# Redistribution of SBUF tile slots across the pools of the fused conformer step, with a DRAM spill of the conv outputs and a reopened accumulation group in the Strassen products

A Trainium2 kernel in Tile, reviewed for correctness before it was run.

## The reference

~~~python
import jax, jax.numpy as jnp
from jax import lax
import numpy as np
D_MODEL = 2048
BATCH = 1
SEQ = 512
DEPTH = 1
DEC_BATCH = 1
DEC_SEQ = 64
PAST_LEN = 1024
CHUNK = 64
N_LEFT_CHUNKS = 8
ATT_WIN = N_LEFT_CHUNKS * CHUNK
CONV_W = 31
D_CONV = D_MODEL // 2
HEAD_DIM = 128
N_ATT_HEADS = 4
D_ATT = N_ATT_HEADS * HEAD_DIM
N_MEM_HEADS = 4
D_MEM = N_MEM_HEADS * HEAD_DIM
N_MEM = 256
REL_CLIP = 128
D_MIX = D_CONV + D_ATT + D_MEM
IN_WIDTHS = (D_CONV, D_CONV, D_CONV, D_ATT, D_ATT, D_ATT, D_ATT, D_MEM, D_MEM)
D_IN = sum(IN_WIDTHS)
ALPHA = (2 * DEPTH) ** 0.25
BETA = (8 * DEPTH) ** -0.25
LN_EPS = 1e-5
kernel_name = "hymba_streaming_conformer_step"
def layer_norm(x, g, b):
    xf = x.astype(jnp.float32)
    mu = jnp.mean(xf, axis=-1, keepdims=True)
    var = jnp.mean(jnp.square(xf - mu), axis=-1, keepdims=True)
    return ((xf - mu) * lax.rsqrt(var + LN_EPS) * g.astype(jnp.float32) + b.astype(jnp.float32)).astype(x.dtype)
def split_in_proj(h):
    idx = [int(s) for s in np.cumsum(IN_WIDTHS)[:-1]]
    return jnp.split(h, idx, axis=-1)
def conv_branch(a, b, left, conv_w, conv_b, ln_g, ln_b, w_pw):
    u = a * jax.nn.sigmoid(b)
    up = jnp.concatenate([left.astype(u.dtype), u], axis=1)
    y = lax.conv_general_dilated(up, conv_w[:, None, :].astype(u.dtype), window_strides=(1,), padding='VALID',
                                 dimension_numbers=('NWC', 'WIO', 'NWC'), feature_group_count=D_CONV)
    y = layer_norm(y + conv_b, ln_g, ln_b)
    y = jax.nn.silu(y) @ w_pw
    return y, up[:, -(CONV_W - 1):]
def rel_position_bias(table, q_pos, k_pos):
    d = jnp.clip(q_pos[:, None] - k_pos[None, :], -REL_CLIP, REL_CLIP) + REL_CLIP
    return table[:, d].astype(jnp.float32)
def chunk_attention_prompt(q, k, v, table):
    B, T, H, Dh = q.shape
    nc = T // CHUNK
    qc = q.reshape(B, nc, CHUNK, H, Dh)
    pad = jnp.zeros((B, ATT_WIN, H, Dh), k.dtype)
    kp = jnp.concatenate([pad, k], axis=1).reshape(B, nc + N_LEFT_CHUNKS, CHUNK, H, Dh)
    vp = jnp.concatenate([pad, v], axis=1).reshape(B, nc + N_LEFT_CHUNKS, CHUNK, H, Dh)
    kb = jnp.concatenate([kp[:, i:i + nc] for i in range(N_LEFT_CHUNKS + 1)], axis=2)
    vb = jnp.concatenate([vp[:, i:i + nc] for i in range(N_LEFT_CHUNKS + 1)], axis=2)
    band = ATT_WIN + CHUNK
    bias = rel_position_bias(table, jnp.arange(CHUNK) + ATT_WIN, jnp.arange(band))
    valid = (jnp.arange(nc)[:, None] * CHUNK + jnp.arange(band)[None, :]) >= ATT_WIN
    s = jnp.einsum('bcqhd,bckhd->bchqk', qc, kb, preferred_element_type=jnp.float32) * (HEAD_DIM ** -0.5)
    s = jnp.where(valid[None, :, None, None, :], s + bias[None, None], -1e30)
    p = jax.nn.softmax(s, axis=-1)
    o = jnp.einsum('bchqk,bckhd->bcqhd', p.astype(v.dtype), vb)
    return o.reshape(B, T, H * Dh)
def chunk_attention_sample(q, k, v, k_cache, v_cache, table):
    B, T, H, Dh = q.shape
    L = k_cache.shape[1]
    kk = jnp.concatenate([k_cache.astype(k.dtype), k], axis=1)
    vv = jnp.concatenate([v_cache.astype(v.dtype), v], axis=1)
    bias = rel_position_bias(table, jnp.arange(T), jnp.arange(L + T) - L)
    s = jnp.einsum('bqhd,bkhd->bhqk', q, kk, preferred_element_type=jnp.float32) * (HEAD_DIM ** -0.5)
    p = jax.nn.softmax(s + bias[None], axis=-1)
    o = jnp.einsum('bhqk,bkhd->bqhd', p.astype(vv.dtype), vv)
    return o.reshape(B, T, H * Dh)
def memory_attention(q, mk, mv):
    B, T, H, Dh = q.shape
    s = jnp.einsum('bthd,bnhd->bhtn', q, mk.astype(q.dtype), preferred_element_type=jnp.float32) * (HEAD_DIM ** -0.5)
    p = jax.nn.softmax(s, axis=-1)
    o = jnp.einsum('bhtn,bnhd->bthd', p.astype(q.dtype), mv.astype(q.dtype))
    return o.reshape(B, T, H * Dh)
def layer_step(x, mk, mv, conv_left, k_cache, v_cache, w_in, conv_w, conv_b, conv_ln_g, conv_ln_b,
               w_pw, rel_table, w_out, ln_g, ln_b):
    B, T, _ = x.shape
    ca, cb, cg, q, k, v, ag, mq, mg = split_in_proj(x @ w_in)
    conv_out, conv_state = conv_branch(ca, cb, conv_left, conv_w, conv_b, conv_ln_g, conv_ln_b, w_pw)
    q = q.reshape(B, T, N_ATT_HEADS, HEAD_DIM)
    k = k.reshape(B, T, N_ATT_HEADS, HEAD_DIM)
    v = v.reshape(B, T, N_ATT_HEADS, HEAD_DIM)
    if k_cache is None:
        att = chunk_attention_prompt(q, k, v, rel_table)
    else:
        att = chunk_attention_sample(q, k, v, k_cache, v_cache, rel_table)
    mem = memory_attention(mq.reshape(B, T, N_MEM_HEADS, HEAD_DIM), mk, mv)
    mix = jnp.concatenate([conv_out * jax.nn.silu(cg), att * jax.nn.silu(ag), mem * jax.nn.silu(mg)], axis=-1)
    y = layer_norm(ALPHA * x + mix @ w_out, ln_g, ln_b)
    return y, conv_state, k, v
def setup_inputs(seed: int = 0) -> dict:
    key = jax.random.key(seed)
    ks = jax.random.split(key, 20)
    att_cache = min(ATT_WIN, PAST_LEN)
    def nrm(k, shape, s):
        return jax.random.normal(k, shape, jnp.float32) * s
    return {
        "x_prompt": nrm(ks[0], (BATCH, SEQ, D_MODEL), 1.0),
        "x_sample": nrm(ks[1], (DEC_BATCH, DEC_SEQ, D_MODEL), 1.0),
        "mem_prompt": nrm(ks[2], (BATCH, N_MEM, D_MODEL), 1.0),
        "cache_conv": nrm(ks[3], (DEPTH, DEC_BATCH, CONV_W - 1, D_CONV), 0.5),
        "cache_att_k": nrm(ks[4], (DEPTH, DEC_BATCH, att_cache, N_ATT_HEADS, HEAD_DIM), 1.0),
        "cache_att_v": nrm(ks[5], (DEPTH, DEC_BATCH, att_cache, N_ATT_HEADS, HEAD_DIM), 1.0),
        "cache_mem_k": nrm(ks[6], (DEPTH, DEC_BATCH, N_MEM, N_MEM_HEADS, HEAD_DIM), 1.0),
        "cache_mem_v": nrm(ks[7], (DEPTH, DEC_BATCH, N_MEM, N_MEM_HEADS, HEAD_DIM), 1.0),
        "w_in": nrm(ks[8], (DEPTH, D_MODEL, D_IN), D_MODEL ** -0.5),
        "conv_w": nrm(ks[9], (DEPTH, CONV_W, D_CONV), CONV_W ** -0.5),
        "conv_b": nrm(ks[10], (DEPTH, D_CONV), 0.02),
        "conv_ln_g": 1.0 + nrm(ks[11], (DEPTH, D_CONV), 0.05),
        "conv_ln_b": nrm(ks[12], (DEPTH, D_CONV), 0.02),
        "w_pw": nrm(ks[13], (DEPTH, D_CONV, D_CONV), D_CONV ** -0.5),
        "rel_table": nrm(ks[14], (DEPTH, N_ATT_HEADS, 2 * REL_CLIP + 1), 0.1),
        "w_mem_kv": nrm(ks[15], (DEPTH, D_MODEL, 2 * D_MEM), D_MODEL ** -0.5),
        "w_out": nrm(ks[16], (DEPTH, D_MIX, D_MODEL), BETA * D_MIX ** -0.5),
        "ln_g": 1.0 + nrm(ks[17], (DEPTH, D_MODEL), 0.05),
        "ln_b": nrm(ks[18], (DEPTH, D_MODEL), 0.02),
    }
def reference(x_prompt, x_sample, mem_prompt, cache_conv, cache_att_k, cache_att_v, cache_mem_k, cache_mem_v,
              w_in, conv_w, conv_b, conv_ln_g, conv_ln_b, w_pw, rel_table, w_mem_kv, w_out, ln_g, ln_b):
    B, T, _ = x_prompt.shape
    n_mem = mem_prompt.shape[1]
    keep = min(ATT_WIN, T)
    xp, xs = x_prompt, x_sample
    conv_p, kp_l, vp_l, mk_l, mv_l = [], [], [], [], []
    conv_s, ks_l, vs_l = [], [], []
    for l in range(DEPTH):
        mk, mv = jnp.split(mem_prompt @ w_mem_kv[l], 2, axis=-1)
        mk = mk.reshape(B, n_mem, N_MEM_HEADS, HEAD_DIM)
        mv = mv.reshape(B, n_mem, N_MEM_HEADS, HEAD_DIM)
        left = jnp.zeros((B, CONV_W - 1, D_CONV), xp.dtype)
        xp, cs, k, v = layer_step(xp, mk, mv, left, None, None, w_in[l], conv_w[l], conv_b[l], conv_ln_g[l],
                                  conv_ln_b[l], w_pw[l], rel_table[l], w_out[l], ln_g[l], ln_b[l])
        conv_p.append(cs)
        kp_l.append(k[:, T - keep:])
        vp_l.append(v[:, T - keep:])
        mk_l.append(mk)
        mv_l.append(mv)
        xs, cs2, k2, v2 = layer_step(xs, cache_mem_k[l], cache_mem_v[l], cache_conv[l], cache_att_k[l],
                                     cache_att_v[l], w_in[l], conv_w[l], conv_b[l], conv_ln_g[l], conv_ln_b[l],
                                     w_pw[l], rel_table[l], w_out[l], ln_g[l], ln_b[l])
        conv_s.append(cs2)
        ks_l.append(k2)
        vs_l.append(v2)
    return (xp, xs, jnp.stack(conv_p), jnp.stack(kp_l), jnp.stack(vp_l), jnp.stack(mk_l), jnp.stack(mv_l),
            jnp.stack(conv_s), jnp.stack(ks_l), jnp.stack(vs_l))
_drawn_inputs = setup_inputs
def setup_inputs(seed=0):
    import zlib
    import numpy as np
    out = dict(_drawn_inputs(seed))
    spreads = {}
    factors = {'cache_att_k': 7.623,
     'cache_att_v': 5.949,
     'cache_mem_k': 4.817,
     'cache_mem_v': 3.848,
     'conv_b': 8.0,
     'conv_ln_g': 7.51,
     'conv_ln_b': 28.857,
     'rel_table': 8.0,
     'ln_b': 2.846}
    for name, (base, spread) in spreads.items():
        noise = np.random.default_rng([zlib.crc32(name.encode()), seed]).standard_normal(out[name].shape)
        drawn = base * np.exp(spread * noise) if base else spread * noise
        out[name] = __import__('jax').numpy.asarray(drawn.astype(out[name].dtype))
    for name, factor in factors.items():
        out[name] = (out[name] * factor).astype(out[name].dtype)
    return out
~~~

## The kernel before

This version deadlocked:

~~~text
DeadlockException: Deadlock detected!
Tile mix_1038_7538 (needed by I-7539, InstTensorCopy from kernel.py::832) is waiting for a slot of tag 't9' of pool 'spool' (bufs=16); all of that tag's slots are held by x_106_505, x_107_508, x_15_113, x_16_116, x_40_198, x_41_201, x_54_261, x_55_264, x_68_324, x_69_327, x_7_91, x_82_387, x_83_390, x_8_97, x_95_448, x_96_451.
Tile pS_573_4369 (needed by I-4392, InstTensorScalarPtr from kernel.py::563) is waiting for a slot of tag 't6' of pool 'spool' (bufs=11); all of that tag's slots are held by acc_563_4304, bias_557_4289, pA_571_4367, pB_572_4368, s1_561_4300, up_514_3900, up_562_4302, vh_457_3443, vh_460_3449, vh_463_3455, vh_466_3461.
Tile wlo_624_4812 (needed by I-4814, InstTensorTensor from kernel.py::146) is waiting for a slot of tag 'w' of pool 'wpool' (bufs=14); all of that tag's slots are held by whi_579_4416, whi_582_4482, whi_596_4570, whi_603_4645, whi_616_4741, whi_623_4811, wlo_580_4417, wlo_583_4483, wlo_597_4571, wlo_604_4646, wlo_617_4742, wraw_598_4574, wraw_605_4649, wraw_618_4745.
If the tiles on a line above must be live at the same time, raise bufs= for their tag or give some of them another tag.
  line 1030, in kernel: with _tile.TileContext(nc) as tc:
~~~

Parts that the change does not touch are left out, as marked.

~~~python
from collections import deque
from contextlib import ExitStack
import concourse.bass as bass
import concourse.tile as tile
from concourse import mybir
from concourse.masks import make_identity
from concourse._compat import with_exitstack
F32 = mybir.dt.float32
F32R = mybir.dt.float32r
AF = mybir.ActivationFunctionType
ALU = mybir.AluOpType
AX = mybir.AxisListType
P = 128
NP_TOK = 512
NS_TOK = 64
NT = NP_TOK + NS_TOK
D = 2048
KD = D // P
H = 4
NMEM = 256
NCB = 8
TAPS = 31
UPW = 30 + NP_TOK + 30 + NS_TOK
ACCW = NP_TOK + 30 + NS_TOK
ALPHA = 2.0 ** 0.25
EPS = 1e-5
SCALE = 128.0 ** -0.5
N6 = 11
N5 = 24
NW = 14
HALF = NT // 2
HP = NP_TOK // 2
HS = NS_TOK // 2
C_CA, C_CB, C_CG, C_Q, C_K, C_V, C_AG, C_MQ, C_MG = (0, 1024, 2048, 3072, 3584, 4096, 4608, 5120, 5632)
OUT_K = list(range(8, 16)) + list(range(0, 8))
TAP_RATE = 6
TAP_RATE_KV = 6
WARM = 8
CONV_PAIRS = [(C_CA + j * P, C_CB + j * P) for j in range(NCB)]
GATE_PAIRS = [(C_CG + j * P, C_CG + (j + 1) * P) for j in range(0, NCB, 2)]
PAIRS = CONV_PAIRS + GATE_PAIRS
AHEAD = 5
# ... lines 43 to 84 left out
def hymba_kernel(ctx: ExitStack, tc: tile.TileContext, wst, xT, memT, xp, xs, kcT, vc, mkcT, mvc, biasx,
# ... lines 86 to 90 left out
    cpool = ctx.enter_context(tc.tile_pool(name="cpool", bufs=1))
    wpool = ctx.enter_context(tc.tile_pool(name="wpool", bufs=4))
    spool = ctx.enter_context(tc.tile_pool(name="spool", bufs=1))
    dpool = ctx.enter_context(tc.tile_pool(name="dpool", bufs=1, space=bass.MemoryType.DRAM))
    ppool = ctx.enter_context(tc.tile_pool(name="ppool", bufs=8, space=bass.MemoryType.PSUM))
# ... lines 96 to 99 left out
    def t6(shape, name, dt=F32):
        return spool.tile(shape, dt, tag="t6", bufs=N6, name=nm(name))
    def t5(shape, name, dt=F32):
        return spool.tile(shape, dt, tag="t5", bufs=N5, name=nm(name))
    def small(shape, name, tag="sm", bufs=16):
        return spool.tile(shape, F32, tag=tag, bufs=bufs, name=nm(name))
    def bank(name):
        return ppool.tile([P, 512], F32, tag="bank", name=nm(name))
    def t9(name):
        return spool.tile([P, 4, HALF], F32R, tag="t9", bufs=KD, name=nm(name))
    def wtile(name, dt=F32):
        return wpool.tile([P, 1024], dt, tag="w", bufs=NW, name=nm(name))
    def dram(shape, name):
        name = nm(name)
        return dpool.tile(shape, F32, tag=name, name=name)
    wraw, whi, wlo, sum3 = {}, {}, {}, {}
    def w_fetch(b):
# ... lines 117 to 119 left out
        return wraw[b]
    def w_load(i):
        if i < len(plan):
            for b in item_blocks(plan[i]):
# ... lines 124 to 174 left out
    def tileA(rhs, nstage, ntaps=0):
        accs = [bank("accA") for _ in range(2)]
        klist = list(range(8, 16)) + list(range(8)) if nstage == 2 else list(range(8))
        for s in range(nstage):
            hi, lo = next_stage()
            for kk in range(8):
# ... lines 181 to 184 left out
                for pi, (mv, stat) in enumerate(((xh, hi), (xl, hi), (xh, lo))):
                    for c, acc in enumerate(accs):
                        nc.tensor.matmul(acc[:, :HALF], stat[:, ws], mv[:, c], start=ki == 0 and pi == 0,
                                         stop=ki == len(klist) - 1 and pi == 2)
            pump(ntaps)
        return accs
    def tileB(lhs, tiles, sample, klist, ntaps=0, before=None, early=False):
        accs = [bank("accB") for _ in tiles]
        sacc = bank("accS") if sample else None
        nk = len(klist)
        for s in range(nk // 2):
            if before:
                before(s)
            hi, lo = next_stage()
            for kk in range(2):
                ki = 2 * s + kk
                k = klist[ki]
                ws = slice(kk * 512, (kk + 1) * 512)
                st, en = ki == 0, ki == nk - 1
                if early and st:
                    for t, acc in zip(tiles, accs):
                        nc.tensor.matmul(acc, lhs(k, t)[0], hi[:, ws], start=True, stop=False)
                    for t, acc in zip(tiles, accs):
                        nc.tensor.matmul(acc, lhs(k, t)[0], lo[:, ws], start=False, stop=False)
                    for t, acc in zip(tiles, accs):
                        nc.tensor.matmul(acc, lhs(k, t)[1], hi[:, ws], start=False, stop=False)
                else:
                    for t, acc in zip(tiles, accs):
                        lh, ll = lhs(k, t)
                        nc.tensor.matmul(acc, lh, hi[:, ws], start=st, stop=False)
                        nc.tensor.matmul(acc, ll, hi[:, ws], start=False, stop=False)
                        nc.tensor.matmul(acc, lh, lo[:, ws], start=False, stop=en)
                if sample:
                    ss = sample(k)
                    nc.tensor.matmul(sacc, ss, hi[:, ws], start=st, stop=False)
                    nc.tensor.matmul(sacc, ss, lo[:, ws], start=False, stop=en)
            pump(ntaps)
        return accs, sacc
    xt = [None] * KD
    xraw = {}
    def load_x(k):
        xraw[k] = t6([P, 2, HALF], "xraw")
        nc.sync.dma_start(xraw[k], xT[:, k])
    def split_x(k, pieces=((0, NT),)):
        xt[k] = t9("x")
        raw = xraw[k].rearrange("p a b -> p (a b)")
        full = xt[k].rearrange("p a b -> p (a b)")
        for c0, c1 in pieces:
            nc.scalar.copy(full[:, c0:c1], raw[:, c0:c1])
        nc.vector.tensor_sub(full[:, NT:], raw, full[:, :NT].bitcast(F32))
    forms = {}
    def token_forms(k):
# ... lines 237 to 243 left out
        hi = t5([P, 2, HALF], "t13h", F32R)
        lo = t5([P, 2, HALF], "t13l", F32R)
        nc.scalar.copy(hi, ta)
        nc.vector.tensor_sub(lo, ta, hi.bitcast(F32))
        t2 = t5([P, 2, HALF], "t2", F32R)
        nc.scalar.copy(t2[:, 0], tb[:, 0])
        nc.vector.tensor_sub(t2[:, 1], tb[:, 0], t2[:, 0].bitcast(F32))
        nc.scalar.copy(xt[k][:, 1], tb[:, 1])
        nc.vector.tensor_sub(xt[k][:, 3], tb[:, 1], xt[k][:, 1].bitcast(F32))
        forms[k] = (hi, lo, t2)
    FORM = {"B11": lambda k: (xt[k][:, 0], xt[k][:, 2]),
            "B21": lambda k: (xt[k + 8][:, 0], xt[k + 8][:, 2]),
# ... lines 256 to 260 left out
    def first_loads():
        wraw[blocks[0]] = wtile("wraw")
        whi[0] = wtile("whi", F32R)
        wlo[0] = wtile("wlo", F32R)
        raw0 = wraw[blocks[0]]
        first = xraw[0] = t6([P, 2, HALF], "xraw")
        for c in range(2):
            nc.sync.dma_start(first[:, c], xT[:, 0, c])
            if c == 0:
                nc.scalar.dma_start(raw0[:, :512], wst[0][:, :512])
        load_x(8)
        nc.scalar.dma_start(raw0[:, 512:], wst[0][:, 512:])
        for i in range(2):
            ws = slice(i * 512, (i + 1) * 512)
            nc.vector.tensor_copy(whi[0][:, ws], raw0[:, ws])
            split_x(8 * i, ((0, HALF), (HALF, NT)) if i == 0 else ((0, NT),))
            nc.vector.tensor_sub(wlo[0][:, ws], raw0[:, ws], whi[0][:, ws].bitcast(F32))
        for s in range(1, 3):
            load_x(s)
            load_x(s + 8)
            w_load(s)
        split_x(1)
        split_x(9)
    warm = cpool.tile([P, 512], mybir.dt.bfloat16, name="warm")
    nc.vector.memset(warm, 0.0)
    wbank = bank("warm")
    for i in range(WARM):
        nc.tensor.matmul(wbank, warm[:, :P], warm, start=True, stop=True)
    first_loads()
    ident = cpool.tile([P, P], F32, name="ident")
    make_identity(nc, ident)
    ones = cpool.tile([P, P], F32, name="ones")
    nc.gpsimd.memset(ones, 1.0 / 1024)
    epsc = cpool.tile([P, 1], F32, name="epsc")
    nc.gpsimd.memset(epsc, EPS)
    mhalf = cpool.tile([P, 8], F32, name="mhalf")
    nc.gpsimd.memset(mhalf, -0.5)
    cw_sb = cpool.tile([P, NCB, TAPS], F32, name="cw_sb")
    cp_sb = cpool.tile([P, 3, NCB], F32, name="cp_sb")
    cc_sb = cpool.tile([P, NCB, 30], F32, name="cc_sb")
    cs_sb = cpool.tile([P, NCB, 60], F32, name="cs_sb")
    def xstep(s):
        if s + 3 < 8:
            load_x(s + 3)
            load_x(s + 11)
            w_load(s + 3)
        if 0 < s < 7:
            split_x(s + 1)
            split_x(s + 9)
        if s > 0:
            token_forms(s - 1)
    def xrhs(k):
        return xt[k][:, 0:2], xt[k][:, 2:4]
    def xlhs(k, t):
        c, o = t // 2, (t % 2) * P
        return xt[k][:, c, o:o + P], xt[k][:, 2 + c, o:o + P]
    def xsl(k):
        xs_ = spool.tile([P, P], F32R, tag="xs", bufs=3, name=nm("xs"))
        nc.scalar.copy(xs_.rearrange("p (a b) -> p a b", a=4), xt[k][:, :, HP:HALF].bitcast(F32))
        return xs_
    v_dram = [dram([P, 512], "vd") for _ in range(5)]
    vaccs, vsacc = tileB(xlhs, range(4), xsl, [k for s in range(8) for k in (s, s + 8)], before=xstep, early=True)
    token_forms(7)
    for t in range(4):
        vt = t6([P, 512], "v")
        nc.scalar.copy(vt, vaccs[t])
        nc.gpsimd.dma_start(v_out[t * P:(t + 1) * P], vt)
        nc.gpsimd.dma_start(v_dram[t], vt)
    vt = t6([P, 512], "v")
    vtmp = t6([P, 512], "vtmp")
    nc.scalar.copy(vtmp[:64], vsacc[64:128])
    nc.vector.tensor_add(vt[:64], vsacc[:64], vtmp[:64])
    nc.gpsimd.dma_start(v_out[NP_TOK:NT], vt[:64])
    nc.gpsimd.dma_start(v_dram[4][:64], vt[:64])
    nc.sync.dma_start(cw_sb, convw)
    nc.sync.dma_start(cp_sb[:, 0], convb)
    nc.sync.dma_start(cp_sb[:, 1], clg)
    nc.sync.dma_start(cp_sb[:, 2], clb)
    nc.sync.dma_start(cc_sb, cconvT)
    up_dram = [dram([P, UPW], "upd") for _ in range(NCB)]
    cg_dram = [dram([P, NT], "cgd") for _ in range(NCB)]
    def product(acc, form, first):
        hi, lo = next_stage()
        for k in range(8):
            ws = slice(k * P, (k + 1) * P)
            xh, xl = FORM[form](k)
            nc.tensor.matmul(acc[:, :HALF], hi[:, ws], xh, start=first and k == 0, stop=False)
            nc.tensor.matmul(acc[:, :HALF], hi[:, ws], xl, start=False, stop=False)
            nc.tensor.matmul(acc[:, :HALF], lo[:, ws], xh, start=False, stop=k == 7)
        pump()
    def conv_sink(j):
        def second(neg, b0):
            nc.scalar.activation(neg[:, 1], neg[:, 1], AF.Sigmoid, scale=-1.0)
            yield
            nc.scalar.activation(neg[:, 0], b0[:, :HALF], AF.Sigmoid, scale=-1.0)
        def both(c1, sg):
            up = t6([P, UPW], "up")
            nc.gpsimd.memset(up[:, :30], 0.0)
            nc.scalar.copy(up[:, 542:572], cc_sb[:, j])
            nc.vector.tensor_mul(up[:, 30:542].rearrange("p (a b) -> p a b", a=2), c1[:, :, :HP], sg[:, :, :HP])
            nc.vector.tensor_mul(up[:, 572:636].rearrange("p (a b) -> p a b", a=2), c1[:, :, HP:], sg[:, :, HP:])
            nc.scalar.copy(cs_sb[:, j, :30], up[:, 512:542])
            nc.scalar.copy(cs_sb[:, j, 30:], up[:, 606:636])
            nc.gpsimd.dma_start(up_dram[j], up)
        return second, both
    def gate_sink(d1, d2):
        def second(neg, b0):
            nc.scalar.activation(neg[:, 1], neg[:, 1], AF.Silu, scale=-1.0)
            yield
            nc.scalar.activation(neg[:, 0], b0[:, :HALF], AF.Silu, scale=-1.0)
            nc.gpsimd.dma_start(d2, neg.rearrange("p a b -> p (a b)"))
        def both(c1, neg):
            nc.scalar.activation(c1, c1, AF.Silu)
            nc.gpsimd.dma_start(d1, c1.rearrange("p a b -> p (a b)"))
        return second, both
    def strassen(sinks):
        last = None
        for sink in sinks + [None]:
# ... lines 379 to 384 left out
            if last:
# ... lines 386 to 391 left out
                both(qpos, qneg)
            if not sink:
                break
            second, both = sink
# ... lines 396 to 404 left out
            nc.vector.tensor_add(neg[:, 1], b2[:, :HALF], neg[:, 0])
            gen = second(neg, b0)
            next(gen)
            last = (b0, b2, pos, neg, gen, both)
    strassen([conv_sink(j) for j in range(NCB)]
             + [gate_sink(cg_dram[j], cg_dram[j + 1]) for j in range(0, NCB, 2)])
    nc.gpsimd.dma_start(conv_out, cs_sb)
    for k in range(0, 8, 2):
        raw = t6([P, 2, HALF], "xraw2")
        nc.sync.dma_start(raw, xT[:, k:k + 2, 1])
        for i in range(2):
            nc.scalar.copy(xt[k + i][:, 1], raw[:, i])
            nc.vector.tensor_sub(xt[k + i][:, 3], raw[:, i], xt[k + i][:, 1].bitcast(F32))
    v_hi, v_lo = [], []
    def load_v():
        for t in range(4):
            vt = t5([P, 512], "v2")
            nc.sync.dma_start(vt, v_dram[t])
            vh = t6([P, 512], "vh", F32R)
            vl = t5([P, 512], "vl", F32R)
            nc.scalar.copy(vh, vt)
            nc.vector.tensor_sub(vl, vt, vh.bitcast(F32))
            v_hi.append(vh)
            v_lo.append(vl)
        nc.sync.dma_start(vs[:64], v_dram[4][:64])
    vs = t5([P, 512], "vs")
    mixraw = {}
    def mem_attn(h, qh, ql, qs, gate_ref):
        kc = t5([P, 256], "mkc")
        nc.sync.dma_start(kc, mkcT[:, h])
        vcx = t5([P, 2, P], "mvc")
        nc.sync.dma_start(vcx, mvc[:, h])
        yield
        kh, kl = (m[:, h % 2] for m in mk_sb[h // 2])
        scs = []
        for g in range(2):
            sc = bank("msc")
            for j in range(2):
                t = 2 * g + j
                ts, js = slice(t * P, (t + 1) * P), slice(j * 256, (j + 1) * 256)
                nc.tensor.matmul(sc[:, js], qh[:, ts], kh, start=True, stop=False)
                nc.tensor.matmul(sc[:, js], qh[:, ts], kl, start=False, stop=False)
                nc.tensor.matmul(sc[:, js], ql[:, ts], kh, start=False, stop=True)
            scs.append(sc)
        ssc = bank("msc")
        nc.tensor.matmul(ssc[:64, :256], qs, kc, start=True, stop=True)
# ... lines 451 to 475 left out
        for b in range(2):
# ... lines 477 to 483 left out
            nc.vector.tensor_sub(pl, tb, ph.bitcast(F32))
            pT.append((ph, pl))
        tb = bank("mpt")
        for b in range(2):
# ... lines 488 to 513 left out
    def evac_q(accs):
        qh = t5([P, 512], "qh", F32R)
        ql = t5([P, 512], "ql", F32R)
        qs = small([P, 64], "qs", tag="qs", bufs=2)
        for c, a in enumerate(accs):
            cs = slice(c * HP, (c + 1) * HP)
            nc.scalar.copy(qh[:, cs], a[:, :HP])
# ... lines 521 to 523 left out
    def evac_act(accs, name, func, alloc=t5):
        d = alloc([P, 2, HALF], name)
        for c, a in enumerate(accs):
            nc.scalar.activation(d[:, c], a[:, :HALF], func)
        return d
    def self_attn(h, qh, ql, qs, kh, kl, k, gref):
        bt = t6([P, 640], "bias")
        nc.sync.dma_start(bt, biasx[h])
        nc.gpsimd.memset(bt[:64, 576:640], -1e30)
        kc = t5([P, 512], "kc")
        nc.sync.dma_start(kc, kcT[:, h])
        vcx = t5([P, 4, P], "vc")
        nc.sync.dma_start(vcx, vc[:, h])
        yield
        bA, bB, bC, bD = bank("sA"), bank("sB"), bank("sC"), bank("sD")
# ... lines 539 to 614 left out
        TS = t5([P, 320], "pTS")
# ... lines 616 to 622 left out
        for b, ph, pl in ((0, T0, L0), (1, T1[:, :384], L1[:, :384]), (2, T2[:, :256], T2[:, 256:]),
                          (3, T1[:, 384:], L1[:, 384:])):
            o = ob[:, b * P:]
            nc.tensor.matmul(o, v_hi[b][:, hs], ph, start=b == 0, stop=False)
            nc.tensor.matmul(o, v_hi[b][:, hs], pl, start=False, stop=False)
            nc.tensor.matmul(o, v_lo[b][:, hs], ph, start=False, stop=b == 3)
        os_ = bank("sos")
        for b in range(4):
# ... lines 631 to 637 left out
    def self_block(h):
        k = evac2(tileA(xrhs, 2, TAP_RATE), "k")
        nc.gpsimd.dma_start(kT_out[:, h], k.rearrange("p a b -> p (a b)"))
        kh = t5([P, 512], "kh", F32R)
        kl = t5([P, 512], "kl", F32R)
# ... lines 643 to 646 left out
        gref = [None]
        side.append(self_attn(h, qh, ql, qs, kh, kl, k, gref))
        gref[0] = evac_act(tileA(xrhs, 2, TAP_RATE), "ag", AF.Silu)
    mraw = {}
    mv_sb, mk_sb = [], []
    def load_mem(k):
        raw = t5([P, NMEM], "mraw")
        nc.sync.dma_start(raw, memT[:, k])
        mraw[k] = raw
    def mem_kv():
# ... lines 657 to 660 left out
        for k in range(KD):
            if k + 3 < KD:
                load_mem(k + 3)
            mh = t5([P, NMEM], "mh", F32R)
            ml = t5([P, NMEM], "ml", F32R)
            nc.scalar.copy(mh, mraw[k])
            nc.vector.tensor_sub(ml, mraw[k], mh.bitcast(F32))
            hi, lo = next_stage()
            st, en = k == 0, k == KD - 1
            for t in range(2):
                ts = slice(t * P, (t + 1) * P)
                nc.tensor.matmul(mvacc[t], mh[:, ts], hi[:, 512:], start=st, stop=False)
                nc.tensor.matmul(mvacc[t], mh[:, ts], lo[:, 512:], start=False, stop=False)
                nc.tensor.matmul(mvacc[t], ml[:, ts], hi[:, 512:], start=False, stop=en)
            for h in range(H):
                hs = slice(h * P, (h + 1) * P)
                nc.tensor.matmul(mkacc[h][:, :NMEM], hi[:, hs], mh, start=st, stop=False)
                nc.tensor.matmul(mkacc[h][:, :NMEM], hi[:, hs], ml, start=False, stop=False)
                nc.tensor.matmul(mkacc[h][:, :NMEM], lo[:, hs], mh, start=False, stop=en)
            if k % 2:
                pump(TAP_RATE_KV)
        for h in range(0, H, 2):
            mk = t6([P, 2, NMEM], "mk")
            mkh = t6([P, 2, NMEM], "mkh", F32R)
            mkl = t5([P, 2, NMEM], "mkl", F32R)
            for j in range(2):
                nc.scalar.copy(mk[:, j], mkacc[h + j][:, :NMEM])
            nc.scalar.copy(mkh, mk)
            nc.vector.tensor_sub(mkl, mk, mkh.bitcast(F32))
            nc.gpsimd.dma_start(mkT_out[:, h:h + 2], mk)
            mk_sb.append((mkh, mkl))
        for t in range(2):
            mv = t5([P, 512], "mv")
            mvh = t5([P, 512], "mvh", F32R)
            mvl = t5([P, 512], "mvl", F32R)
            nc.vector.tensor_copy(mv, mvacc[t])
            nc.scalar.copy(mvh, mv)
            nc.vector.tensor_sub(mvl, mv, mvh.bitcast(F32))
            nc.gpsimd.dma_start(mv_out[t * P:(t + 1) * P], mv)
            mv_sb.append((mvh, mvl))
    def mem_block(h):
        qh, ql, qs = evac_q(tileA(xrhs, 2, TAP_RATE))
        gref = [None]
        side.append(mem_attn(h, qh, ql, qs, gref))
        gref[0] = evac_act(tileA(xrhs, 2, TAP_RATE), "mg", AF.Silu)
    ysb = [None] * NCB
    ups = {}
    s1 = [None]
    def queue_conv(j):
        acc = []
        up = [None]
        def fetch(j):
            ups[j] = t6([P, UPW], "up")
            nc.sync.dma_start(ups[j], up_dram[j])
        def first():
            for i in (j, j + 1):
                if i < NCB and i not in ups:
                    fetch(i)
            up[0] = ups[j]
            a = spool.tile([P, ACCW], F32, tag="t6", bufs=N6, name=nm("acc"))
            acc.append(a)
            nc.vector.tensor_scalar(a, up[0][:, :ACCW], cw_sb[:, j, 0:1], cp_sb[:, 0, j:j + 1], op0=ALU.mult, op1=ALU.add)
        def tap(t):
            def f():
                nc.vector.scalar_tensor_tensor(acc[0], up[0][:, t:t + ACCW], cw_sb[:, j, t:t + 1], acc[0],
                                               op0=ALU.mult, op1=ALU.add)
            return f
        def last():
            t = TAPS - 1
            y = t5([P, NT], "y")
            o = NP_TOK + 30
            for w, o, ys in ((HP, 0, slice(0, HP)), (HS, o, slice(HP, HALF))):
                yv = y.rearrange("p (a b) -> p a b", a=2)[:, :, ys]
                uv, av = (m.rearrange("p (a b) -> p a b", a=2)
                          for m in (up[0][:, o + t:o + t + 2 * w], acc[0][:, o:o + 2 * w]))
                nc.vector.scalar_tensor_tensor(yv, uv, cw_sb[:, j, t:t + 1], av, op0=ALU.mult, op1=ALU.add)
            ysb[j] = y
            if j == 1:
                s1[0] = t6([P, NT], "s1")
                nc.vector.tensor_add(s1[0], ysb[0], y)
            elif j > 1:
                nc.vector.tensor_add(s1[0], s1[0], y)
            if j == NCB - 1:
                side.append(conv_ln())
        taps.append(first)
        for t in range(1, TAPS - 1):
            taps.append(tap(t))
        taps.append(last)
    def bcast_sum(src, name):
        a, b = bank(name), bank(name)
        nc.tensor.matmul(a[:, :512], ones, src[:, :512], start=True, stop=True)
        nc.tensor.matmul(b[:, :64], ones, src[:, 512:576], start=True, stop=True)
        return a, b
    def conv_ln():
        yield
        a, b = bcast_sum(s1[0], "mean")
        mean = t6([P, NT], "mean")
        nc.scalar.copy(mean[:, :512], a)
        nc.scalar.copy(mean[:, 512:], b[:, :64])
        s2 = t6([P, NT], "s2")
        for j in range(NCB):
            nc.vector.tensor_sub(ysb[j], ysb[j], mean)
            if j == 0:
                nc.scalar.activation(s2, ysb[j], AF.Square)
            else:
                sq = t6([P, NT], "sq")
                nc.scalar.activation(sq, ysb[j], AF.Square)
                nc.vector.tensor_add(s2, s2, sq)
            if j == 3:
                yield
        yield
        yield
        vb = bank("var")
        for t in range(5):
            rows = P if t < 4 else NS_TOK
            nc.tensor.matmul(vb[:rows, t:t + 1], s2[:, t * P:t * P + rows], ones[:, :1], start=True, stop=True)
        rs = small([P, 8], "rs")
        nc.vector.memset(rs, 1.0)
        nc.vector.tensor_scalar(rs[:, :4], vb[:, :4], EPS, None, op0=ALU.add)
        nc.vector.tensor_scalar(rs[:NS_TOK, 4:5], vb[:NS_TOK, 4:5], EPS, None, op0=ALU.add)
        nc.gpsimd.tensor_tensor(rs, rs, mhalf, op=ALU.pow)
        dg = t6([P, NT], "dg")
        for t in range(5):
            rows = P if t < 4 else NS_TOK
            nc.vector.tensor_scalar(dg[:rows, t * P:t * P + rows], ident[:rows, :rows], rs[:rows, t:t + 1], 1024.0,
                                    op0=ALU.mult, op1=ALU.mult)
# ... lines 787 to 790 left out
        nc.tensor.matmul(rb[:, :NS_TOK], ones[:NS_TOK, :], dg[:NS_TOK, NP_TOK:], start=True, stop=True)
        rstd = t6([P, NT], "rstd")
        nc.scalar.copy(rstd[:, :512], ra)
        nc.scalar.copy(rstd[:, 512:], rb[:, :NS_TOK])
        for j in range(NCB):
            nc.vector.tensor_mul(ysb[j], ysb[j], rstd)
            nc.scalar.activation(ysb[j], ysb[j], AF.Silu, bias=cp_sb[:, 2, j:j + 1], scale=cp_sb[:, 1, j:j + 1])
            if j == 3:
                yield
    for j in range(NCB):
        queue_conv(j)
    load_v()
    for h in range(H):
        self_block(h)
    mem_kv()
    for h in range(H):
        mem_block(h)
    while taps:
        pump(1)
    for j in range(3):
        w_split(sidx[0] + j)
    shi, slo = [], []
    drain()
    def load_cg(j):
        scg.append(t6([P, 2, HALF], "cg"))
        nc.sync.dma_start(scg[j].rearrange("p a b -> p (a b)"), cg_dram[j])
    scg = []
    for j in range(3):
        load_cg(j)
    for j in range(NCB):
        hi = t5([P, 2, HALF], "shi", F32R)
        lo = t5([P, 2, HALF], "slo", F32R)
        ys = ysb[j].rearrange("p (a b) -> p a b", a=2)
        nc.scalar.copy(hi, ys)
        nc.vector.tensor_sub(lo, ys, hi.bitcast(F32))
        shi.append(hi)
        slo.append(lo)
    mixs, mixsamp = {}, {}
    def split_mix(i):
        raw = mixraw[i]
        m = t9("mix")
        nc.scalar.copy(m[:, 0:2], raw)
        nc.vector.tensor_sub(m[:, 2:4], raw, m[:, 0:2].bitcast(F32))
        mixs[i] = m
        g = i // 4
        if g not in mixsamp:
            mixsamp[g] = t5([P, 4, P], "mixsamp", F32R)
        nc.scalar.copy(mixsamp[g][:, i % 4].rearrange("p (a b) -> p a b", a=4), m[:, :, HP:HALF].bitcast(F32))
    def srhs(k):
        return shi[k], slo[k]
    for j in range(NCB):
        if j + 3 < NCB:
            load_cg(j + 3)
        acc = tileA(srhs, 1)
        mix = t5([P, 2, HALF], "mixc")
        for c, a in enumerate(acc):
            nc.vector.tensor_mul(mix[:, c], a[:, :HALF], scg[j][:, c])
        mixraw[j] = mix
        split_mix(8 + j)
        split_mix(j)
    def mlhs2(k, t):
        c, o = t // 2, (t % 2) * P
        return mixs[k][:, c, o:o + P], mixs[k][:, 2 + c, o:o + P]
    def msl(k):
        return mixsamp[k // 4][:, k % 4]
    z = {}
    def load_z(n):
        for t in range(5):
            zt = t5([P, 512], "z")
            ns = slice(n * 512, (n + 1) * 512)
            if t < 4:
                nc.sync.dma_start(zt, xp[t * P:(t + 1) * P, ns])
            else:
                nc.sync.dma_start(zt[:64], xs[:, ns])
            z[t, n] = zt
    stats = [cpool.tile([P, 4, 6], F32, name=f"stats{t}") for t in range(5)]
    selc = cpool.tile([5, 2], F32, name="selc")
    nc.sync.dma_start(selc, sel)
    gbrow = []
    for n in range(4):
        raw = t6([5, 512], "gbraw")
        nc.sync.dma_start(raw, lngb[:, n * 512:(n + 1) * 512])
        hi = t6([5, 512], "gbhi", F32R)
        nc.scalar.copy(hi, raw)
        nc.vector.tensor_scalar(raw, raw, selc[:, 0:1], None, op0=ALU.mult)
        gr = t6([5, 512], "gbrow", F32R)
        nc.vector.scalar_tensor_tensor(gr, hi.bitcast(F32), selc[:, 1:2], raw, op0=ALU.mult, op1=ALU.add)
        gbrow.append(gr)
    load_z(0)
    def load_g(n):
        g = t6([P, 512], "gb")
        nc.gpsimd.dma_start(g, lngb[0:1, n * 512:(n + 1) * 512].to_broadcast((P, 512)))
        return g
    def finish_stats(t):
        rows = P if t < 4 else NS_TOK
        mv = small([P, 8], "lnmv")
        aggr = nc.vector.bn_aggr(mv[:rows, :2], stats[t][:rows])
        cc = small([P, 8], "lncc")
        ch = spool.tile([P, 2], F32R, tag="lnch", bufs=4, name=nm("lnch"))
        hi = ch[:rows, 0:1].bitcast(F32)
        nc.gpsimd.memset(cc[:rows, 3:5], 1.0)
        nc.gpsimd.tensor_add(mv[:rows, 2:3], mv[:rows, 1:2], epsc[:rows])
        nc.gpsimd.tensor_tensor(mv[:rows, 3:4], mv[:rows, 2:3], mhalf[:rows, :1], op=ALU.pow)
        nc.gpsimd.tensor_mul(mv[:rows, 4:5], mv[:rows, 0:1], mv[:rows, 3:4])
        nc.gpsimd.tensor_copy(ch[:rows, 0:1], mv[:rows, 4:5])
        nc.gpsimd.tensor_copy(cc[:rows, 0:3:2], hi.to_broadcast([rows, 2]))
        nc.gpsimd.tensor_sub(cc[:rows, 1:2], mv[:rows, 4:5], hi)
        return aggr, mv, cc
    def finish_pe(t, mv, cc):
        rows = P if t < 4 else NS_TOK
        cb = bank("cT")
        nc.tensor.transpose(cb[:5, :rows], cc[:rows, 0:5], ident[:rows, :rows])
        cT = spool.tile([5, P], F32R, tag="cT", bufs=2, name=nm("cTs"))
        nc.scalar.copy(cT[:, :rows], cb[:5, :rows])
        def apply(n):
            zt = z[t, n][:rows]
            tb = bank("t1")
            nc.tensor.matmul(tb[:rows], cT[:, :rows], gbrow[n], start=True, stop=True)
            def last():
                nc.vector.scalar_tensor_tensor(zt, zt, mv[:rows, 3:4], tb[:rows], op0=ALU.mult, op1=ALU.add)
                nc.sync.dma_start(y_out[t * P:t * P + rows, n * 512:(n + 1) * 512], zt)
            return last
        return [lambda n=n: apply(n)() for n in range(4)]
    def settle(t, n, acc, g, scaled=True):
        rows = P if t < 4 else NS_TOK
        zt = z[t, n][:rows]
        if t < 4:
            src = acc
        else:
            tmp = t5([P, 512], "ztmp")
            nc.scalar.copy(tmp[:NS_TOK], acc[NS_TOK:P])
            nc.vector.tensor_add(tmp[:NS_TOK], acc[:NS_TOK], tmp[:NS_TOK])
            src = tmp[:NS_TOK]
        nc.vector.scalar_tensor_tensor(zt, zt, ALPHA, src, op0=ALU.mult, op1=ALU.add)
        nc.vector.bn_stats(stats[t][:rows, n], zt)
        if scaled:
            nc.vector.tensor_mul(zt, zt, g[:rows])
    def scale_g(t, n, g):
        rows = P if t < 4 else NS_TOK
        nc.vector.tensor_mul(z[t, n][:rows], z[t, n][:rows], g[:rows])
    g = load_g(0)
    for n in range(3):
        accs, sacc = tileB(mlhs2, range(4), msl, OUT_K)
        load_z(n + 1)
        g2 = load_g(n + 1)
        for t in range(4):
            settle(t, n, accs[t], g)
        settle(4, n, sacc, g)
        g = g2
    accs = [bank("accB") for _ in range(5)]
    def part(t, s, w):
        for kk in range(2):
            ki = 2 * s + kk
            k = OUT_K[ki]
            ws = slice(kk * 512, (kk + 1) * 512)
            st, en = ki == 0, ki == KD - 1
            if t < 4:
                lh, ll = mlhs2(k, t)
                nc.tensor.matmul(accs[t], lh, w[0][:, ws], start=st, stop=False)
                nc.tensor.matmul(accs[t], ll, w[0][:, ws], start=False, stop=False)
                nc.tensor.matmul(accs[t], lh, w[1][:, ws], start=False, stop=en)
            else:
                nc.tensor.matmul(accs[t], msl(k), w[0][:, ws], start=st, stop=False)
                nc.tensor.matmul(accs[t], msl(k), w[1][:, ws], start=False, stop=en)
    for s in range(4):
        w = next_stage()
# ... lines 957 to 960 left out
    for t in (4, 0, 1, 2, 3):
        todo = []
        for s in range(4):
            if s == 3 and prev and t:
                todo = finish_pe(*prev)
            part(t, 4 + s, held[s])
# ... lines 967 to 977 left out
def kernel(**inputs):
# ... lines 979 to 986 left out
    wst = _np.empty((len(blocks), P, 1024), a["w_in"].dtype)
    for i, st in enumerate(blocks):
        w = srcs[st[1]]
        if st[0] == "A":
            c, kg = st[2], st[3]
            wst[i] = w[kg * 1024:(kg + 1) * 1024, c:c + P].reshape(8, P, P).transpose(1, 0, 2).reshape(P, 1024)
        elif st[0] == "M":
            wst[i] = w[st[2] * P:(st[2] + 1) * P]
        else:
            c = st[2]
            wst[i] = _np.concatenate([w[k * P:(k + 1) * P, c:c + 512] for k in st[3:5]], axis=1)
    xp, xs = a["x_prompt"][0], a["x_sample"][0]
    xcat = _np.concatenate([xp, xs], axis=0)
    halves = _np.concatenate([_np.arange(NT)[o:o + n] for h in range(2)
                              for o, n in ((h * HP, HP), (NP_TOK + h * HS, HS))])
    xT = xcat.T[:, halves].reshape(KD, P, 2, HALF).transpose(1, 0, 2, 3)
    memT = a["mem_prompt"][0].T.reshape(KD, P, NMEM).transpose(1, 0, 2)
    kcT = a["cache_att_k"][0, 0].transpose(2, 1, 0)
    vc = a["cache_att_v"][0, 0].reshape(4, P, H, P).transpose(1, 2, 0, 3)
# ... lines 1006 to 1009 left out
    bias = _np.stack([ext[:, P - 1 - p:P - 1 - p + 640] for p in range(P)], axis=1)
    cconvT = a["cache_conv"][0, 0].T.reshape(NCB, P, 30).transpose(1, 0, 2)
    convw = a["conv_w"][0].T.reshape(NCB, P, TAPS).transpose(1, 0, 2)
    def vec(v):
        return v.reshape(NCB, P).T
    ins = [("wst", wst), ("xT", xT), ("memT", memT), ("xp", xp), ("xs", xs), ("kcT", kcT), ("vc", vc),
           ("mkcT", mkcT), ("mvc", mvc), ("biasx", bias), ("cconvT", cconvT), ("convw", convw),
           ("convb", vec(a["conv_b"][0])), ("clg", vec(a["conv_ln_g"][0])), ("clb", vec(a["conv_ln_b"][0])),
           ("lngb", _np.concatenate([a["ln_g"]] * 3 + [a["ln_b"]] * 2, axis=0)),
           ("sel", _np.array([[0, -1], [0, -1], [-1, 1], [0, 1], [1, -1]], _np.float32))]
    outs = [("y", (NT, D)), ("conv", (P, NCB, 60)), ("kT", (P, H, NT)), ("v", (NT, 512)), ("mkT", (P, H, NMEM)),
            ("mv", (NMEM, 512))]
    nc = _bacc.Bacc("TRN2", target_bir_lowering=False, num_devices=1, dynamic_dma_scratch_size=4096)
    arrays, args = {}, []
    for name, x in ins:
        x = _np.ascontiguousarray(x)
        arrays[f"in_{name}_dram"] = x
        args.append(nc.dram_tensor(f"in_{name}_dram", x.shape, _mybir.dt.from_np(x.dtype), kind="ExternalInput").ap())
    for name, shape in outs:
        args.append(nc.dram_tensor(f"out_{name}_dram", shape, _mybir.dt.float32, kind="ExternalOutput").ap())
    with _tile.TileContext(nc) as tc:
        hymba_kernel(tc, *args)
    r = _run(nc, [arrays], core_ids=[0]).results[0]
    y, conv, kT, v, mkT, mv = (_np.asarray(r[f"out_{name}_dram"]) for name, _ in outs)
    c = _np.ascontiguousarray
    kk = kT.transpose(2, 1, 0)[_np.argsort(halves)]
# ... lines 1036 to 1041 left out
~~~

## The change

The SBUF budget is almost full, so the change fits every tag's live tiles into its existing slots instead of raising `bufs`. Split V and split memory K/V move into the weight tag. Conv outputs go to `y_dram` until the conv layer norm needs them, and split conv activations take over slots left by `x`. `mixsamp` and `ztmp` move to `t6`, and the second half of the mix splits waits until the conv tiles are dead. The Strassen products that add onto an existing bank are marked so that the group check accepts them.

~~~diff
--- before.py
+++ after.py
@@ -299,17 +299,17 @@
     cp_sb = cpool.tile([P, 3, NCB], F32, name="cp_sb")
     cc_sb = cpool.tile([P, NCB, 30], F32, name="cc_sb")
     cs_sb = cpool.tile([P, NCB, 60], F32, name="cs_sb")
     def xstep(s):
-        if s + 3 < 8:
-            load_x(s + 3)
-            load_x(s + 11)
-            w_load(s + 3)
         if 0 < s < 7:
             split_x(s + 1)
             split_x(s + 9)
         if s > 0:
             token_forms(s - 1)
+        if s + 3 < 8:
+            load_x(s + 3)
+            load_x(s + 11)
+            w_load(s + 3)
     def xrhs(k):
         return xt[k][:, 0:2], xt[k][:, 2:4]
     def xlhs(k, t):
         c, o = t // 2, (t % 2) * P
@@ -343,11 +343,11 @@
         hi, lo = next_stage()
         for k in range(8):
             ws = slice(k * P, (k + 1) * P)
             xh, xl = FORM[form](k)
-            nc.tensor.matmul(acc[:, :HALF], hi[:, ws], xh, start=first and k == 0, stop=False)
-            nc.tensor.matmul(acc[:, :HALF], hi[:, ws], xl, start=False, stop=False)
-            nc.tensor.matmul(acc[:, :HALF], lo[:, ws], xh, start=False, stop=k == 7)
+            for i, (stat, mv) in enumerate(((hi, xh), (hi, xl), (lo, xh))):
+                nc.tensor.matmul(acc[:, :HALF], stat[:, ws], mv, start=first and k == 0 and i == 0,
+                                 stop=k == 7 and i == 2, skip_group_check=not first)
         pump()
     def conv_sink(j):
         def second(neg, b0):
             nc.scalar.activation(neg[:, 1], neg[:, 1], AF.Sigmoid, scale=-1.0)
@@ -419,14 +419,13 @@
     def load_v():
         for t in range(4):
             vt = t5([P, 512], "v2")
             nc.sync.dma_start(vt, v_dram[t])
-            vh = t6([P, 512], "vh", F32R)
-            vl = t5([P, 512], "vl", F32R)
-            nc.scalar.copy(vh, vt)
-            nc.vector.tensor_sub(vl, vt, vh.bitcast(F32))
-            v_hi.append(vh)
-            v_lo.append(vl)
+            vw = wtile("vw", F32R)
+            nc.scalar.copy(vw[:, :512], vt)
+            nc.vector.tensor_sub(vw[:, 512:], vt, vw[:, :512].bitcast(F32))
+            v_hi.append(vw[:, :512])
+            v_lo.append(vw[:, 512:])
         nc.sync.dma_start(vs[:64], v_dram[4][:64])
     vs = t5([P, 512], "vs")
     mixraw = {}
     def mem_attn(h, qh, ql, qs, gate_ref):
@@ -680,20 +679,20 @@
             if k % 2:
                 pump(TAP_RATE_KV)
         for h in range(0, H, 2):
             mk = t6([P, 2, NMEM], "mk")
-            mkh = t6([P, 2, NMEM], "mkh", F32R)
-            mkl = t5([P, 2, NMEM], "mkl", F32R)
+            mkw = wtile("mkw", F32R)
+            mkh, mkl = (mkw[:, o:o + 512].rearrange("p (a b) -> p a b", a=2) for o in (0, 512))
             for j in range(2):
                 nc.scalar.copy(mk[:, j], mkacc[h + j][:, :NMEM])
             nc.scalar.copy(mkh, mk)
             nc.vector.tensor_sub(mkl, mk, mkh.bitcast(F32))
             nc.gpsimd.dma_start(mkT_out[:, h:h + 2], mk)
             mk_sb.append((mkh, mkl))
         for t in range(2):
             mv = t5([P, 512], "mv")
-            mvh = t5([P, 512], "mvh", F32R)
-            mvl = t5([P, 512], "mvl", F32R)
+            mvw = wtile("mvw", F32R)
+            mvh, mvl = mvw[:, :512], mvw[:, 512:]
             nc.vector.tensor_copy(mv, mvacc[t])
             nc.scalar.copy(mvh, mv)
             nc.vector.tensor_sub(mvl, mv, mvh.bitcast(F32))
             nc.gpsimd.dma_start(mv_out[t * P:(t + 1) * P], mv)
@@ -704,8 +703,9 @@
         side.append(mem_attn(h, qh, ql, qs, gref))
         gref[0] = evac_act(tileA(xrhs, 2, TAP_RATE), "mg", AF.Silu)
     ysb = [None] * NCB
     ups = {}
+    y_dram = [dram([P, NT], "yd") for _ in range(NCB)]
     s1 = [None]
     def queue_conv(j):
         acc = []
         up = [None]
@@ -733,13 +733,15 @@
                 yv = y.rearrange("p (a b) -> p a b", a=2)[:, :, ys]
                 uv, av = (m.rearrange("p (a b) -> p a b", a=2)
                           for m in (up[0][:, o + t:o + t + 2 * w], acc[0][:, o:o + 2 * w]))
                 nc.vector.scalar_tensor_tensor(yv, uv, cw_sb[:, j, t:t + 1], av, op0=ALU.mult, op1=ALU.add)
-            ysb[j] = y
-            if j == 1:
-                s1[0] = t6([P, NT], "s1")
-                nc.vector.tensor_add(s1[0], ysb[0], y)
-            elif j > 1:
+            nc.gpsimd.dma_start(y_dram[j], y)
+            if j == 0:
+                s1[0] = y
+            elif j == 1:
+                y0, s1[0] = s1[0], t6([P, NT], "s1")
+                nc.vector.tensor_add(s1[0], y0, y)
+            else:
                 nc.vector.tensor_add(s1[0], s1[0], y)
             if j == NCB - 1:
                 side.append(conv_ln())
         taps.append(first)
@@ -752,8 +754,11 @@
         nc.tensor.matmul(b[:, :64], ones, src[:, 512:576], start=True, stop=True)
         return a, b
     def conv_ln():
         yield
+        for j in range(NCB):
+            ysb[j] = t5([P, NT], "y")
+            nc.sync.dma_start(ysb[j], y_dram[j])
         a, b = bcast_sum(s1[0], "mean")
         mean = t6([P, NT], "mean")
         nc.scalar.copy(mean[:, :512], a)
         nc.scalar.copy(mean[:, 512:], b[:, :64])
@@ -817,15 +822,14 @@
     scg = []
     for j in range(3):
         load_cg(j)
     for j in range(NCB):
-        hi = t5([P, 2, HALF], "shi", F32R)
-        lo = t5([P, 2, HALF], "slo", F32R)
+        st = t9("sx")
         ys = ysb[j].rearrange("p (a b) -> p a b", a=2)
-        nc.scalar.copy(hi, ys)
-        nc.vector.tensor_sub(lo, ys, hi.bitcast(F32))
-        shi.append(hi)
-        slo.append(lo)
+        nc.scalar.copy(st[:, 0:2], ys)
+        nc.vector.tensor_sub(st[:, 2:4], ys, st[:, 0:2].bitcast(F32))
+        shi.append(st[:, 0:2])
+        slo.append(st[:, 2:4])
     mixs, mixsamp = {}, {}
     def split_mix(i):
         raw = mixraw[i]
         m = t9("mix")
@@ -833,9 +837,9 @@
         nc.vector.tensor_sub(m[:, 2:4], raw, m[:, 0:2].bitcast(F32))
         mixs[i] = m
         g = i // 4
         if g not in mixsamp:
-            mixsamp[g] = t5([P, 4, P], "mixsamp", F32R)
+            mixsamp[g] = t6([P, 4, P], "mixsamp", F32R)
         nc.scalar.copy(mixsamp[g][:, i % 4].rearrange("p (a b) -> p a b", a=4), m[:, :, HP:HALF].bitcast(F32))
     def srhs(k):
         return shi[k], slo[k]
     for j in range(NCB):
@@ -846,8 +850,9 @@
         for c, a in enumerate(acc):
             nc.vector.tensor_mul(mix[:, c], a[:, :HALF], scg[j][:, c])
         mixraw[j] = mix
         split_mix(8 + j)
+    for j in range(NCB):
         split_mix(j)
     def mlhs2(k, t):
         c, o = t // 2, (t % 2) * P
         return mixs[k][:, c, o:o + P], mixs[k][:, 2 + c, o:o + P]
@@ -916,9 +921,9 @@
         zt = z[t, n][:rows]
         if t < 4:
             src = acc
         else:
-            tmp = t5([P, 512], "ztmp")
+            tmp = t6([P, 512], "ztmp")
             nc.scalar.copy(tmp[:NS_TOK], acc[NS_TOK:P])
             nc.vector.tensor_add(tmp[:NS_TOK], acc[:NS_TOK], tmp[:NS_TOK])
             src = tmp[:NS_TOK]
         nc.vector.scalar_tensor_tensor(zt, zt, ALPHA, src, op0=ALU.mult, op1=ALU.add)
~~~

## The check

The check is the build for the chip, then a run in the instruction-level simulator with its race detector on. The run must end, and the outputs must be finite and agree with the reference within bounds. The ways it can end:

A. it passes
B. a data race: two accesses to the same memory (SBUF, PSUM or DRAM) that nothing orders, a PSUM bank conflict among them
C. a semaphore race: a wait that different increments can meet, or an increment or clear that is not ordered with a wait and can change what the wait sees
D. deadlock or hang: instructions wait on each other for ever, whether the build finds the cycle, the simulator stops, or the run times out
E. NaN or inf turns up in an output or on the way
F. wrong values: finite, but they differ from the reference by more than the check allows
G. a read of memory that was never written or still holds another tile's data, or an access out of bounds
H. the build refuses the kernel: no space, an operand or instruction that the hardware rules do not allow, or a check of the builder such as low-precision accumulation
I. the chip stops the program with an error

## The review, before the run

Slots are the main risk. A tag hands out slots in program order, so it blocks only if, at some first write, all its slots belong to tiles that are accessed by that instruction or later in the code.

**t6 (11).** The old blockage at `pS` held four `vh`, two `up`, `acc`, `s1`, `bias`, `pA` and `pB`. With `vh` gone, that point needs 8. The tail is exact:
- Four `mixsamp`, four `gbrow`, `g`, `g2` and `ztmp` make 11.
- The `gbrow` loop peaks at 4+3+raw+hi+row = 10.
- The pw loop holds at most four `cg` and two `mixsamp`.

In `xstep`, loading after the splits and `token_forms` only lowers the live count.

**w (14).** The held ids in the old message (whi, wlo, wraw in sequence) fit splitting two stages ahead and loading five ahead.
- At a split, the live tiles are two split stages (4), three raws and the new pair, which is 9.
- Four `vw` make 13.
- `mkw` and `mvw` also number four. They are first written after the `mem_kv` loop, whose eight pumps should finish `self_attn(3)`. The two sets therefore do not overlap, and the count is 13 again.
- The three early `w_split` calls before `drain()` also stay at 13.

**t9 (16).** All `x` tiles are dead after the last `mem_block`. Eight `sx` plus eight `mix` from `split_mix(8 + j)` make 16. The separate `split_mix(j)` loop starts after the last `tileA(srhs, 1)`, when `sx` is dead. Inside the old loop it would have overflowed.

**t5 (24).** This place deserves the least trust.
- `conv_ln` reloads eight `y` while the last memory heads wait.
- Suppose the side work runs in queue order. When `mem_attn(2)` starts in `drain()`, the live tiles are 8 `y`, 6 `mixraw`, two `qh`/`ql` pairs, two gates, `mkc` and `mvc`, which is 22.
- After the scores, one query pair and `mkc` die, leaving 19.
- Four transposed `ph`/`pl` and perhaps one sample transpose bring it to 24.
- This holds if the probabilities sit in `t6`, as `pA` and `pB` do in `self_attn`. Those lines are not shown. If they were in `t5`, the kernel would deadlock.
- The final phase needs 20 `z`, which fits.

**PSUM.** `mem_kv` holds six banks, so a concurrent `self_attn(3)` gets two. `ob` and `os_` fit, and the change does not touch this.

**Strassen accumulation.** A non-first product has `start=False`, so nothing clears its bank. By the Trainium skill's PSUM page, such a matmul adds where the written bits are set. `first` set them over the same `[:, :HALF]`, and reads between products do not change them. `skip_group_check=not first` leaves the check on for the opening product. The visible forms agree with a Winograd scheme: T4 overwrites `xt[k][:, 1]`, which is reloaded afterwards. The combination lines are hidden, and the earlier build never reached execution.

**DRAM spill.** `last()` writes `y` completely through the two `ys` ranges before `nc.gpsimd.dma_start(y_dram[j], y)`. `conv_ln` reads the same `[P, NT]` layout back. Tile orders the write and the read through the DRAM tile, as it does for `up_dram`. In `y0, s1[0] = s1[0], t6(...)` the right side is evaluated first, so `y0` is the old tile.

**Views and dtypes.** `vw[:, :512]`, the rearranged `mkw` halves and `st[:, 0:2]` keep the shapes that `v_hi[b][:, hs]`, `m[:, h % 2]` and `mv[:, c]` expect. F32R tiles already lived in tag `w`. High and low halves are disjoint.

**Space.** No tag's largest tile grows. About 225 KB of pool and constants fits 224 KiB less the 4 KiB scratch, if barely.

**Numerics.** The three-term split is unchanged, and the spill is plain fp32.

Every count that can be closed fits, several of them exactly. The remaining doubt is in unseen attention lines.

A 0.57, B 0.02, C 0.01, D 0.23, E 0.02, F 0.07, G 0.02, H 0.05, I 0.01

Forecast: A.

## The result

The version passed the check.

## Why

The earlier run decides where the pressure was. In code order the `x` tiles come first, then the `vh` tiles (3443 to 3461), then `pS` (4369), then the held weight tiles (4416 to 4811) with their waiter `wlo` (4812), and last `mix` (7538). `pS` is the earliest of the three waiters. Both other waiters stand behind it: `mix` waits for `x` tiles that later `tileA(xrhs, ...)` calls still read. So the weight and `t9` lines can follow from the `t6` line, though hidden code keeps this from being proved.

**t6.** At `pS` all 11 slots were taken, four of them by `vh`. Every head reads those in `nc.tensor.matmul(o, v_hi[b][:, hs], ph, ...)`, so they stay live through self attention. `vw = wtile("vw", F32R)` removes them: seven holders plus `pS` make 8.

**w.** The old message shows three raw tiles held. If the hidden stage code splits two stages ahead, as the ids suggest, two split stages and a new pair make 9 with them; the message's further `whi` and `wlo` would then belong to stages whose matmuls had not run. Four `vw` give 13 of 14. The later four, `mkw` and `mvw`, fit the same way if the `vw` tiles are dead by then.

**t9.** Eight `sx` and eight `mix` make 16. The `sx` tiles are all read until the last `tileA(srhs, 1)`, and the separate `split_mix(j)` loop starts after it. Left inside, it would have asked for up to 22 tiles before that point (eight `sx` and two `mix` for each of the first seven `j`). Whether reordering would have rescued it was not run.

**t5.** All 20 `z` tiles exist before `settle(4, 2, ...)`. Four `mixsamp` would bring the tag to 24 and `ztmp` would be the 25th. Both went to `t6`, where 4 `mixsamp`, 4 `gbrow`, `g`, `g2` and `ztmp` make exactly 11. One more live `t6` tile would have had to wait there.

**DRAM spill.** `nc.gpsimd.dma_start(y_dram[j], y)` follows the two writes that fill `y`. `nc.sync.dma_start(ysb[j], y_dram[j])` comes later in code, and Tile derives the order from the DRAM tile. Every `y` written in `last()` can then leave `t5` after its store and its sum. In `y0, s1[0] = s1[0], t6([P, NT], "s1")` the right side is evaluated first. Two statements in the wrong order would have made the sum read a tile that nothing had written.

**Strassen banks.** The three matmuls per `k` keep their operands and order; only the check changes. Each `bank` is `[P, 512]` in fp32, a whole 2 KiB bank, so no other group's opening matmul clears its bits. The Trainium skill's page "PSUM — Partial Sum Buffer" says a matmul without the first flag adds where the bit is set and that Vector and Scalar accesses leave the bits alone. So `start=first and k == 0 and i == 0` adds a later product to the earlier one. A `start=True` on later products would have overwritten it.

The evidence does not settle which edits were needed, since they ran together. It does not show how close `t5` came to 24 in the memory heads, or what the old group check would have said, because the old build stopped first.

## On a chip

The simulator pass does not measure the chip's own arithmetic; the Trainium skill's page "ScalarE: Activation LUTs" gives table-based functions with a per-function error budget, and the kernel leans on `Silu` and `Sigmoid`. The reopened PSUM groups rest on written-bit behaviour measured on trn2, while the chip itself does not guard it, and `skip_group_check=not first` removes the tool's guard for those products. Nothing shown is a run on a chip.

## The review in hindsight

The forecast was right. The deciding step was to take the holders from the old message and recount each tag that received tiles: 8 of 11 at `pS`, 13 of 14 for weights, 16 of 16 in `t9`, 11 of 11 at the tail of `t6`. Checking the receiving tags, not only the relieved ones, is what made a pass credible.

Three places were closed more loosely. "`ob` and `os_` fit, and the change does not touch this" passes over the four banks of `bank("sA"), bank("sB"), bank("sC"), bank("sD")`, at least two of which must be free before six of the eight banks go to `mem_kv`. Being untouched proved little, since the earlier build had never got through.

"About 225 KB of pool and constants fits 224 KiB less the 4 KiB scratch" compares a rounded sum with 225,280 bytes, so the margin was not worked out.

"If they were in `t5`, the kernel would deadlock" is too firm: a count above the slots is necessary for the deadlock, but other ready work may run ahead and free one. The pass does not tell in which tag the hidden probability tiles sit.

## What to carry to other kernels

When tiles move from one tag to another to cure a slot deadlock, recount the tag that receives them at its own fullest point, including the tail of the kernel. Read a deadlock message by placing its waiters in code order: the earliest one may explain the rest. Code that an earlier build never got past has not been shown to work, even when the change leaves it alone. When a group check is switched off, show that the bank is not shared and that only the first matmul of the sum carries `start`.
